# A change to a kernel

A Trainium2 kernel in raw Bass for eight cores. Each change is traced through the code before it is run; then its result is given, and at the end why.

## The inputs

From the reference program:

~~~python
D_MODEL = 1024
BATCH = 8
SEQ = 4096
DEPTH = 2
N_EVEN = (DEPTH + 1) // 2
N_ODD = DEPTH // 2
D_A = D_MODEL // 2
CONV_WIDTH = 31
CONV_PAD = CONV_WIDTH // 2
N_POOL = 4
POOL_WINDOWS = (2, 4, 8, 16)
D_B = D_MODEL // 2
G_POOL = D_B // N_POOL
N_FOURIER = 4
D_C = D_MODEL // 2
H_C = D_C // N_FOURIER
N_SGU = 4
D_D = D_MODEL // 2
H_D = D_D // N_SGU
CHUNK = 128
D_IN_EVEN = 2 * D_A + D_B
D_IN_ODD = D_C + 2 * D_D
D_MIX = D_A + D_B
D_FF = ((8 * D_MODEL // 3 + 255) // 256) * 256
EPS = 1e-6
kernel_name = "hybrid_conv_pool_fourier_sgu_encoder"
def setup_inputs(seed: int = 0) -> dict:
    key = jax.random.key(seed)
    ks = jax.random.split(key, 24)
    f32 = jnp.float32
    nrm = lambda k, shape, scale: jax.random.normal(k, shape, f32) * scale
    return {
        'x': jax.random.normal(ks[0], (BATCH, SEQ, D_MODEL), f32),
        'mix_norm_g': 1.0 + nrm(ks[1], (DEPTH, D_MODEL), 0.02),
        'ffn_norm_g': 1.0 + nrm(ks[2], (DEPTH, D_MODEL), 0.02),
        'ev_w_in': nrm(ks[3], (N_EVEN, D_MODEL, D_IN_EVEN), D_MODEL ** -0.5),
        'ev_conv_w': nrm(ks[4], (N_EVEN, CONV_WIDTH, D_A), CONV_WIDTH ** -0.5),
        'ev_conv_b': nrm(ks[5], (N_EVEN, D_A), 0.02),
        'ev_ln_g': 1.0 + nrm(ks[6], (N_EVEN, D_A), 0.02),
        'ev_ln_b': nrm(ks[7], (N_EVEN, D_A), 0.02),
        'ev_pool_w': nrm(ks[8], (N_EVEN, N_POOL, G_POOL, G_POOL), G_POOL ** -0.5),
        'ev_pool_scale': 1.0 + nrm(ks[9], (N_EVEN, N_POOL, G_POOL), 0.02),
        'ev_w_out': nrm(ks[10], (N_EVEN, D_MIX, D_MODEL), D_MIX ** -0.5),
        'od_w_in': nrm(ks[11], (N_ODD, D_MODEL, D_IN_ODD), D_MODEL ** -0.5),
        'od_fourier_w': nrm(ks[12], (N_ODD, N_FOURIER, H_C, H_C), H_C ** -0.5),
        'od_v_ln_g': 1.0 + nrm(ks[13], (N_ODD, N_SGU, H_D), 0.02),
        'od_v_ln_b': nrm(ks[14], (N_ODD, N_SGU, H_D), 0.02),
        'od_spatial_w': nrm(ks[15], (N_ODD, N_SGU, CHUNK, CHUNK), CHUNK ** -0.5),
        'od_spatial_b': 1.0 + nrm(ks[16], (N_ODD, N_SGU, CHUNK), 0.02),
        'od_w_out': nrm(ks[17], (N_ODD, D_MIX, D_MODEL), D_MIX ** -0.5),
        'ffn_w_gate': nrm(ks[18], (DEPTH, D_MODEL, D_FF), D_MODEL ** -0.5),
        'ffn_w_up': nrm(ks[19], (DEPTH, D_MODEL, D_FF), D_MODEL ** -0.5),
        'ffn_w_down': nrm(ks[20], (DEPTH, D_FF, D_MODEL), D_FF ** -0.5),
        'final_norm_g': 1.0 + nrm(ks[21], (D_MODEL,), 0.02),
    }
~~~

## The kernel

This version passes the check below. Parts that the changes do not touch are left out, as marked.

~~~python
import numpy as np
from contextlib import ExitStack
import concourse.bass as bass
import concourse.mybir as mybir
from concourse.bass_utils import run_bass_kernel_spmd
F32 = mybir.dt.float32
BF16 = mybir.dt.bfloat16
AF = mybir.ActivationFunctionType
ALU = mybir.AluOpType
S = 4096
D = 1024
DFF = 2816
NT = S // 128
NJ = DFF // 128
EPS = 1e-6
NSLOT = 4
class Eng:
    def __init__(self, es, nc, eng, name):
        self.e = eng
        self.name = name
        self.sem = es.enter_context(nc.semaphore("es_" + name))
        self.cnt = 0
        self.seen = {}
    def wait(self, sem, val):
        k = id(sem)
        if self.seen.get(k, 0) >= val:
            return
        self.e.wait_ge(sem, val)
        self.seen[k] = val
    def sig(self, ins):
        self.cnt += 1
        ins.then_inc(self.sem, 1)
        return (self.sem, self.cnt)
class Dep:
    def __init__(self):
        self.w = {}
        self.r = {}
        self.key = None
        self.dead = False
def put(d, ev):
    k = id(ev[0])
    if k not in d or d[k][1] < ev[1]:
        d[k] = ev
class K:
    def __init__(self, es, nc):
# ... lines 46 to 53 left out
        self.ps = es.enter_context(nc.psum_tensor("ps", [128, 8, 512], F32))
        self.psd = [Dep() for _ in range(8)]
# ... lines 56 to 63 left out
    def take(self, key, lo, hi):
        d = Dep()
        d.key = key
        for (l, h, o) in self.spans:
            if l < hi and lo < h:
                o.dead = True
                for ev in list(o.w.values()) + list(o.r.values()):
                    put(d.r, ev)
        self.spans.append((lo, hi, d))
        return d
    def buf(self, name, off, shape, dt, n=None):
        sz = 2 if dt == BF16 else 4
        fs = int(np.prod(shape)) * sz
        self.uid += 1
        assert self.base + off + fs * (n or 1) <= self.end, name
        full = [128] + ([n] if n else []) + list(shape)
        t = self.nc.alloc_sbuf_tensor_at("%s_%d" % (name, self.uid), full, dt, offset=self.base + off,
                                          align_bytes=16)
        deps = []
        old = list(self.spans)
        for i in range(n or 1):
            lo, hi = off + i * fs, off + (i + 1) * fs
            d = Dep()
            d.key = (name, i)
            for (l, h, o) in old:
                if l < hi and lo < h:
                    o.dead = True
                    for ev in list(o.w.values()) + list(o.r.values()):
                        put(d.r, ev)
            self.spans.append((lo, hi, d))
            deps.append(d)
        return t, (deps if n else deps[0])
    def lazy(self, name, off, shape, dt, n, parts=None):
        fs = int(np.prod(shape)) * (2 if dt == BF16 else 4)
        self.uid += 1
        t = self.nc.alloc_sbuf_tensor_at("%s_%d" % (name, self.uid), [128, n] + list(shape), dt,
                                         offset=self.base + off, align_bytes=16)
        return t, Lazy(self, name, off, fs, parts)
    def split(self, d, n):
        out = []
        lo, hi = [(l, h) for (l, h, o) in self.spans if o is d][0]
        for i in range(n):
            x = Dep()
            x.key = d.key + (i,)
            x.r = dict(d.r)
            self.spans.append((lo, hi, x))
            out.append(x)
        return out
    def _pre(self, eng, reads, writes, addw=()):
        assert not any(d.dead for d in list(reads) + list(writes) + list(addw)), "bytes given away"
        for d in reads:
            for ev in d.w.values():
                eng.wait(*ev)
        for d in writes:
            for ev in list(d.w.values()) + list(d.r.values()):
                eng.wait(*ev)
        for d in addw:
            for ev in d.r.values():
                eng.wait(*ev)
    def _post(self, ev, reads, writes, addw=()):
        for d in reads:
            put(d.r, ev)
        for d in writes:
            d.w = {id(ev[0]): ev}
            d.r = {}
        for d in addw:
            put(d.w, ev)
    def op(self, eng, fn, reads=(), writes=(), addw=()):
        self._pre(eng, reads, writes, addw)
        ev = eng.sig(fn(eng.e))
        self._post(ev, reads, writes, addw)
        return ev
    def mm(self, mms, reads=(), writes=(), addw=()):
        self._pre(self.pe, reads, writes, addw)
        extra = []
        ins = None
        for m in mms:
            o, l, r, st, sp = m[:5]
            if len(m) > 5:
                self._pre(self.pe, m[5], ())
                extra += m[5]
            ins = self.nc.tensor.matmul(o, lhsT=l, rhs=r, start=st, stop=sp)
        ev = self.pe.sig(ins)
        self._post(ev, list(reads) + extra, writes, addw)
        return ev
    def dma(self, q, pairs, reads=(), writes=(), addw=(), own=None, transpose=False):
        self._pre(q, reads, writes, addw)
        own = own or (list(writes) + list(addw))[0]
        key = (q.name, own.key)
        if key not in self.dmas:
            self.nsem += 1
            self.dmas[key] = [self.es.enter_context(self.nc.semaphore("ds%d" % self.nsem)), 0]
        s = self.dmas[key]
        for (o, i) in pairs:
            ins = q.e.dma_start(out=o, in_=i, transpose=True) if transpose else q.e.dma_start(out=o, in_=i)
            s[1] += 16
            ins.then_inc(s[0], 16)
        ev = (s[0], s[1])
        self._post(ev, reads, writes, addw)
        return ev
    def banks(self, n=1):
        if n == 2 and self.bank_ptr % 2:
            self.bank_ptr += 1
        b = self.bank_ptr % self.nb
        self.bank_ptr += n
        return b
    def barrier(self):
        evs = [(e.sem, e.cnt) for e in self.engs if e.cnt] + [tuple(s) for s in self.dmas.values()]
        for e in self.engs:
            for ev in evs:
                e.wait(*ev)
class Lazy:
    def __init__(self, k, name, off, fs, parts):
        self.k, self.name, self.off, self.fs, self.parts = k, name, off, fs, parts
        self.d = {}
    def __getitem__(self, i):
        if i not in self.d:
            d = self.k.take((self.name, i), self.off + i * self.fs, self.off + (i + 1) * self.fs)
            self.d[i] = self.k.split(d, self.parts) if self.parts else d
        return self.d[i]
KB = 1024
NAT = 16 * (np.arange(128) % 8) + np.arange(128) // 8
def runs(a, n=512):
    a = np.asarray(a).reshape(128, -1, n)
    return np.ascontiguousarray(a.transpose(1, 0, 2))
def make_consts():
# ... lines 190 to 209 left out
    c["mask"] = np.tile(np.eye(8), (16, 1)).astype(np.float32)
# ... lines 211 to 227 left out
IN_SHAPES = {
# ... lines 229 to 246 left out
def run_pipeline(n, stages, extra=None):
    mx = max(sk for sk, _ in stages)
    for i in range(n + mx):
        for sk, fn in stages:
            t = i - sk
            if 0 <= t < n:
                fn(t)
        if extra is not None:
            extra(i)
def build():
    nc = bass.Bass("TRN2", target_bir_lowering=False)
    T = {n: nc.dram_tensor(n, s, F32, kind="ExternalInput").ap() for n, s in IN_SHAPES.items()}
    out = nc.dram_tensor("out", [NT, 128, D], F32, kind="ExternalOutput").ap()
    xres = nc.dram_tensor("xres", [NT, 128, D], F32, kind="Internal").ap()
    xr1 = nc.dram_tensor("xr1", [NT, 128, D], F32, kind="Internal").ap()
    xnat = nc.dram_tensor("xnat", [NT, 128, D], F32, kind="Internal").ap()
    hdr = nc.dram_tensor("hdr", [NT, 128, D], BF16, kind="Internal").ap()
    pdr = nc.dram_tensor("pdr", [NT, 128, 512], BF16, kind="Internal").ap()
    by_phase = lambda a: a.rearrange("(f t) (q p) d -> f p (t q) d", f=2, p=16)
    cdr = nc.dram_tensor("cdr", [S, 512], BF16, kind="Internal").ap()
    with ExitStack() as es:
        k = K(es, nc)
        pe, act, dve, pool, sp = k.engs
        ps, psd = k.ps, k.psd
        BIG, d_BIG1 = k.buf("BIG", 0, [8, 128], BF16, NT)
        dB = [k.split(d, 2) for d in d_BIG1]
# ... lines 273 to 287 left out
        def rr(key, n):
            i = rrc.get(key, 0)
            rrc[key] = i + 1
            return i % n
        def load_gbc(idx, off, psum):
            t, d = k.buf("gbc", off, [D], F32)
            k.dma(sp, [(t[:], T["norm_g"][idx])], writes=[d])
            if not psum:
                o, wr = t[:], [d]
            else:
                o, wr = ps[:, 6:8, :].rearrange("p b n -> p (b n)"), [psd[6], psd[7]]
            return (o, wr), lambda: k.op(dve, lambda e: e.tensor_scalar(
                out=o, in0=t[:], scalar1=float(np.sqrt(D)), scalar2=None, op0=ALU.mult), reads=[d], writes=wr)
        class Ring:
            def __init__(self, slots):
                self.s = slots
                self.n = 0
            def next(self):
                self.n += 1
                return self.s[(self.n - 1) % len(self.s)]
        def ring(name, off, shape, dt, n):
            t, d = k.buf(name, off, shape, dt, n)
            return Ring([(t[:, i], d[i]) for i in range(n)])
        def rstd(o, i, wide, reads, d):
            m = i.shape[-1]
            ec = epsd[:] if wide else cst_[:, 1, 0:m]
            k.op(pool, lambda e: e.tensor_tensor(out=o, in0=i, in1=ec, op=ALU.add), reads=reads + [d_epsd, d_cst_],
                 writes=[d])
            k.op(pool, lambda e: e.tensor_tensor(out=o, in0=o, in1=cst_[:, 0, 0:m], op=ALU.pow), writes=[d])
        class Norm:
            def __init__(self, gbc, hb):
                self.gbc, self.d_gbc = gbc or (None, None)
                self.hb = hb
                self.st = {}
            def stat(self, t, ap, dep):
                s = rr("ss", 8)
                h, d_h = self.hb.next()
                self.st[t] = [s, ap, dep, h, d_h]
                k.op(act, lambda e: e.activation(out=h, in_=ap, func=AF.Square, accum_out=ssb[:, s, :]),
                     reads=[dep], writes=[d_h, d_ss[s]])
                rstd(ssb[:, s, :], ssb[:, s, :], True, [], d_ss[s])
            def scale(self, t):
                s, ap, dep, h, d_h = self.st[t]
                k.op(dve, lambda e: e.scalar_tensor_tensor(out=h, in0=ap, scalar=ssb[:, s, :],
                                                           in1=self.gbc, op0=ALU.mult, op1=ALU.mult),
                     reads=[dep, d_ss[s]] + self.d_gbc, writes=[d_h])
            def tr(self, t):
                h, d_h = self.st[t][3:]
                k.dma(sp, [(BIG[:, t, :, :], h)], reads=[d_h], writes=dB[t], transpose=True)
            def tr_pe(self, t, ident, d_ident, eng=1):
                h, d_h = self.st[t][3:]
                b = k.banks(2)
                pv = ps[:, b:b + 2, :].rearrange("p b (k q) -> p (b k) q", q=128)
                k.mm([(pv[:, kk, :], h[:, kk * 128:(kk + 1) * 128], ident[:], True, True) for kk in range(8)],
                     reads=[d_h, d_ident], writes=[psd[b], psd[b + 1]])
                evac(eng, BIG[:, t, :, :], pv, [psd[b], psd[b + 1]], dB[t])
            def store(self, t):
                h, d_h = self.st[t][3:]
                k.dma(sp, [(by_phase(hdr)[t // 16, t % 16], h)], reads=[d_h], addw=[d_hdr[t // 16]], own=d_h)
        def dma_runs(q, o, i, **kw):
            return k.dma(q, [(o.rearrange("p (b n) -> p b n", n=512), i.rearrange("b p n -> p b n"))], **kw)
        def h_tr(t):
            k.dma(sp, [(BIG[:, t, :, :], hdr[t])], reads=[d_hdr[t // 16]], writes=dB[t], transpose=True)
        def evac(which, o, i, reads, writes=(), addw=()):
            if which == 0:
                k.op(act, lambda e: e.activation(out=o, in_=i, func=AF.Copy), reads=reads, writes=writes, addw=addw)
            else:
                k.op(dve, lambda e: e.tensor_copy(out=o, in_=i), reads=reads, writes=writes, addw=addw)
        def load_w_in(name, off):
            w, d = k.buf("w_in", off, [8, 512], BF16, 3)
            for i in range(3):
                k.dma(pool, [(w[:, i, :, :], T[name][i].rearrange("k p n -> p k n"))], writes=[d[i]])
            return w, d
        def load_w_out(name, off):
            w, d = k.buf("w_out", off, [D], BF16, 8)
            for i in (4, 6, 0, 2):
                dma_runs(pool, w[:, i:i + 2, :].rearrange("p k n -> p (k n)"),
                         T[name][i:i + 2].rearrange("k b p n -> (k b) p n"), writes=d[i:i + 2])
            return w, d
        class Weights:
            def __init__(self, l, off):
                self.l = l
                self.n = 0
                self.w, self.d = k.buf("wgu", off, [2, 8, 128], BF16, NSLOT)
            def fetch(self, upto):
                while self.n < min(upto, 4 * NJ):
                    s = self.n % NSLOT
                    dma_runs(pool, self.w[:, s].rearrange("p a b c -> p (a b c)"), T["ffn_wgu"][self.l, self.n % NJ],
                             writes=[self.d[s]])
                    self.n += 1
        class OutProj:
            def __init__(self, nrm, wo, d_wo, src, src_dep, dst, dst_dep, xr):
                self.nrm, self.wo, self.d_wo = nrm, wo, d_wo
                self.src, self.src_dep, self.dst, self.dst_dep = src, src_dep, dst, dst_dep
                self.xr = xr
                self.st = {}
            def load(self, t):
                x, d = self.xr.next()
                self.st[t] = [x, d, None]
                k.dma(sp, [(x, self.src(t))], reads=[self.src_dep[t]] if self.src_dep else [], writes=[d])
            def mm(self, t, part=None):
                if self.st[t][2] is None:
                    self.st[t][2] = k.banks(2)
                b = self.st[t][2]
                order = (4, 5, 6, 7, 0, 1, 2, 3)
                sel = order if part is None else order[4 * part:4 * part + 4]
                hs = [0, 1] if part is None else [part]
                for nh in range(2):
                    k.mm([(ps[:, b + nh, :], BIG[:, t, kk, :], self.wo[:, kk, nh * 512:(nh + 1) * 512], kk == 4, kk == 3,
                           [self.d_wo[kk]]) for kk in sel],
                         reads=[dB[t][0 if h else 1] for h in hs],
                         **({"addw": [psd[b + nh]]} if part == 1 else {"writes": [psd[b + nh]]}))
            def add(self, t):
                x, d, b = self.st[t]
                k.op(dve, lambda e: e.tensor_tensor(out=x, in0=x, in1=ps[:, b:b + 2, :].rearrange("p b n -> p (b n)"),
                                                    op=ALU.add), reads=[psd[b], psd[b + 1]], writes=[d])
                k.dma(sp, [(self.dst[t], x)], reads=[d], writes=[self.dst_dep[t]], own=d)
                self.nrm.stat(t, x, d)
        def ffn(l, W, op, nrm, gfin, xr, src, src_dep, bg=None, pre_down3=None, bgd=None, wdt=None, wd_at=None, pro=None):
# ... lines 407 to 410 left out
            for c in range(4):
                st = {}
                def up(j, tg):
                    s = (c * NJ + j) % NSLOT
                    t0 = c * 8 + tg * 4
# ... lines 416 to 427 left out
                def s_load(i):
                    t = c * 8 + i
                    x, d = xr.next()
                    st[i] = [x, d, None]
                    k.dma(sp, [(x, src[t])], reads=[src_dep[t]], writes=[d])
                def s_mm(i):
                    b = k.banks(2)
                    st[i][2] = b
                    for nh in range(2):
                        k.mm([(ps[:, b + nh, :], gT[:, j, i * 128:(i + 1) * 128], wd[:, j, nh * 512:(nh + 1) * 512],
                               j == 0, j == NJ - 1, [d_gT2[j][i // 4], d_wd[j]]) for j in range(NJ)],
                             writes=[psd[b + nh]])
# ... lines 440 to 539 left out
        def x_at(t):
            return (xin2[:, t - 4], d_xin2[t - 4]) if 4 <= t < 8 else (xin[:, t % 4], d_xin[t % 4])
# ... lines 542 to 546 left out
        w_in, d_w1 = k.buf("w_in", 108 * KB, [8, 512], BF16, 3)
        WP, WA, WG = 0, 1, 2
        d_w = [k.split(d, 2) for d in d_w1]
# ... lines 550 to 555 left out
        def n_load(t):
            x, d = x_at(t)
            k.dma(sp, [(x, T["x"][t])], reads=[] if t < 2 else d_w[WP] if t < 6 else [d_w[WA][0]], writes=[d])
        for t in range(1, 8):
            n_load(t)
        b = k.banks(1)
        k.mm([(ps[:, b, :], warm[:, 0:128], warm[:], True, True) for _ in range(26)], reads=[d_warm], writes=[psd[b]])
        hb3, hb2 = ring("hb", 148 * KB, [D], BF16, 3), ring("hb2", 98 * KB, [D], BF16, 2)
        nrm = Norm(gbc0, Ring(hb3.s + hb2.s))
        UTP = 288
# ... lines 566 to 577 left out
        def late_consts(t):
            if t == 5:
                dma_runs(pool, band[:].rearrange("p a b c -> p (a b c)"), T["band"], writes=[d_band])
            if t == 9:
                dma_runs(pool, wsh[:].rearrange("p a b -> p (a b)"), T["ev_conv"], writes=[d_wsh])
            if t == 12:
                k.dma(pool, [(maskf[:], T["mask"])], writes=[d_mask])
                k.dma(pool, [(brow[0:1, :], T["ev_conv_b"])], writes=[d_brow])
                k.dma(pool, [(pwT[:], T["ev_pool_wT"])], writes=[d_pwT])
                k.dma(act, [(evec[:], T["ev_vec"])], writes=[d_evec])
                for v in (0, 272):
                    k.op(pool, lambda e: e.memset(UT[:, :, :, v:v + 16], 0.0), addw=[x for d in d_UT for x in d])
        def n_stat(t):
            nrm.stat(t, *x_at(t))
        def n_tr(t):
            if t < 8:
                nrm.tr_pe(t, ident, d_ident)
            else:
                nrm.tr(t)
        def p_proj(t):
            b = k.banks(1)
            k.mm([(ps[:, b, :], BIG[:, t, kk, :], w_in[:, WP, kk, :], kk == 0, kk == 7) for kk in range(8)],
                 reads=d_w[WP] + dB[t], writes=[psd[b]])
            r = rr("pst", 2)
            evac(0, pst[:, r, :], ps[:, b, :], [psd[b]], [d_pst[r]])
            k.dma(act, [(by_phase(pdr)[t // 16, t % 16], pst[:, r, :])], reads=[d_pst[r]], addw=[d_pdr[t // 16]],
                  own=d_pst[r])
        def ag(t):
            hf, p = divmod(t, 16)
            bl = []
            for w in (WG, WA):
                b = k.banks(1)
                bl.append(b)
                k.mm([(ps[:, b, :], BIG[:, t, kk, :], w_in[:, w, kk, :], kk == 0, kk == 7) for kk in range(8)],
                     reads=d_w[w] + dB[t], writes=[psd[b]])
            s = rr("sg", 2)
            k.op(act, lambda e: e.activation(out=sg[:, s, :], in_=ps[:, bl[0], :], func=AF.Sigmoid),
                 reads=[psd[bl[0]]], writes=[d_sg[s]])
            k.op(dve, lambda e: e.tensor_tensor(out=U[:, hf, :, p, :],
# ... lines 617 to 619 left out
        def ag_half(t, h):
            bl = []
            for w in (WG, WA):
                b = k.banks(1)
                bl.append(b)
                k.mm([(ps[:, b, 0:256], BIG[:, t, kk, :], w_in[:, w, kk, 256 * h:256 * h + 256], kk == 0, kk == 7)
                      for kk in range(8)], reads=[d_w[w][h]] + dB[t], writes=[psd[b]])
            s = rr("sg", 2)
            k.op(act, lambda e: e.activation(out=sg[:, s, 0:256], in_=ps[:, bl[0], 0:256], func=AF.Sigmoid),
                 reads=[psd[bl[0]]], writes=[d_sg[s]])
            k.op(dve, lambda e: e.tensor_tensor(out=U[:, 0, 32 * h:32 * h + 32, t, :],
# ... lines 631 to 633 left out
        def u_tr(hf, i):
            k.dma(sp, [(UT[:, i, :, 16 + 128 * hf:144 + 128 * hf],
                        U[:, hf, 8 * i:8 * i + 8, :, :].rearrange("q g p c -> q (g p c)"))],
                  reads=[d_U[hf]], addw=[d_UT[i][hf]], transpose=True)
        def pool_bank(tg, g):
            b = k.banks(1)
            mms = []
            rd = {}
            for ti in range(4):
                t = tg * 4 + ti
                srcs = []
                if t > 0:
                    srcs.append((t - 1, 3))
                srcs.append((t, 1 if t == 0 else (2 if t == NT - 1 else 0)))
                if t < NT - 1:
                    srcs.append((t + 1, 4))
                for si, (tt, v) in enumerate(srcs):
                    mms.append((ps[:, b, ti * 128:(ti + 1) * 128], p_at(tt)[0][:, g * 128:(g + 1) * 128],
                                band[:, g, v, :], si == 0, si == len(srcs) - 1))
                    rd[tt] = p_at(tt)[1]
            k.mm(mms, reads=[d_band] + list(rd.values()), writes=[psd[b]])
            f = tg // 4
            q0 = (tg % 4) * 32
            evac(g % 2, BIG[:, 16 * f:16 * f + 16, 4 + g, q0:q0 + 32].rearrange("p o (t q) -> p o t q", t=4),
                 ps[:, b, :].rearrange("p (t o q) -> p o t q", t=4, q=8),
                 [psd[b]], addw=[dB[t][1] for t in range(16 * f, 16 * f + 16)])
        pbuf = {}
        def p_at(t):
            return pbuf[t]
        def p_load(lo, hi, off):
            t_, d_ = k.buf("p_sb%d" % lo, off, [512], BF16, hi - lo)
            for t in range(lo, hi):
                pbuf[t] = (t_[:, t - lo], d_[t - lo])
            for t in range(lo, hi, 4):
                n = min(4, hi - t)
                k.dma(sp, [(t_[:, t - lo:t - lo + n], pdr[t:t + n].rearrange("t p d -> p t d"))],
                      reads=[d_pdr[t // 16], d_pdr[(t + n - 1) // 16]], writes=d_[t - lo:t - lo + n])
# ... lines 671 to 678 left out
        def norm_step():
            i = ni[0]
            ni[0] += 1
            if 8 <= i + 2 < NT:
                n_load(i + 2)
            if 0 <= i - 3 < NT:
                n_tr(i - 3)
            if 0 <= i - 1 < NT:
                nrm.scale(i - 1)
            if i < NT:
                n_stat(i)
        for fn, t in jobs:
            if fn == p_proj:
                while ni[0] < min(t + 5 if t < 6 else t + 8, NT + 3):
                    norm_step()
            fn(t)
            if fn == ag:
                late_consts(t)
            if fn == ag and 16 <= t < 24:
                u_tr(0, t - 16)
            if fn == ag and t == 25:
                p_load(0, 15, 132 * KB)
        W0, d_W0 = k.buf("Wc", 96 * KB, [4, 48, 8], BF16)
# ... lines 702 to 709 left out
        def wgen(i):
            w = Wc[i % 2]
            k.op(dve, lambda e: e.tensor_tensor(
                out=w[:].rearrange("p g j c -> p (g j) c"),
                in0=wsh[:, 4 * i:4 * i + 4, :].rearrange("p g j -> p (g j)").unsqueeze(2).to_broadcast([128, 192, 8]),
                in1=maskf[:].unsqueeze(1).to_broadcast([128, 192, 8]), op=ALU.mult),
                reads=[d_wsh, d_mask], writes=[d_Wc[i % 2]])
        def conv(i):
            for blk in range(2):
                b = k.banks(1)
                mms = [(ps[:, b, :], onesr[0:1, :].to_broadcast([1, 128]),
                        brow[0:1, 32 * i:32 * i + 32].rearrange("o (g c) -> o g c", c=8).unsqueeze(2)
                        .to_broadcast([1, 4, 16, 8]), True, False)]
                for gl in range(4):
                    for dq in range(3):
                        c0 = 15 + dq + 128 * blk
                        mms.append((ps[:, b, gl * 128:(gl + 1) * 128], UT[:, i // 2, 4 * (i % 2) + gl, c0:c0 + 128],
                                    Wc[i % 2][:, gl, dq * 16:(dq + 1) * 16, :], False,
                                    gl == 3 and dq == 2))
                k.mm(mms, reads=[d_brow, d_onesr, d_Wc[i % 2], d_UT[i // 2][0], d_UT[i // 2][1]], writes=[psd[b]])
                evac(0, z[blk][:, :, 32 * i:32 * i + 32].rearrange("q o (g c) -> q g o c", c=8),
                     ps[:, b, :].rearrange("q (g o c) -> q g o c", g=4, c=8), [psd[b]], addw=d_z[blk])
# ... lines 732 to 735 left out
        def ln_stat(n):
            t0, t1 = groups[n]
            r = n % 2
            for t in range(t0, t1):
                k.op(dve, lambda e: e.bn_stats(out=bst[:, 0, t - t0, :], in_=z[t // 16][:, t % 16, :]),
                     reads=[d_z[t // 16][t % 16]], addw=[d_bst[0]])
            for i in range(t1 - t0):
                k.op(dve, lambda e: e.bn_aggr(out=mv[:, r, i, :], in_=bst[:, 0, i, :]), reads=[d_bst[0]],
                     addw=[d_mv[r]])
            m = t1 - t0
            rstd(rs[:, r, 0, 0:m], mv[:, r, 0:m, 1], False, [d_mv[r]], d_rs[r])
        def ln_norm(n):
# ... lines 748 to 753 left out
            for t in range(t0, t1):
                if t < 16:
                    v, d_v = vn.next()
                else:
                    v, d_v = vn_at(t)
                k.op(act, lambda e: e.activation(out=v, in_=z[t // 16][:, t % 16, :], func=AF.Identity,
                                                 scale=rs[:, r, 0, t - t0:t - t0 + 1],
                                                 bias=rs[:, r, 1, t - t0:t - t0 + 1]),
# ... lines 762 to 764 left out
        def vn_at(t):
            return (BIG[:, t + 1, 0:4, :].rearrange("p c q -> p (c q)"), dB[t + 1][0]) if t < NT - 1 else vn31
        def vn_tr(t):
            v, d_v = vn_at(t)
            k.dma(sp, [(BIG[:, t, 0:4, :], v)], reads=[d_v], writes=[dB[t][0]], transpose=True)
        lnv = {}
        LN_PE = 8
        def ln_silu(n):
            t0, t1 = groups[n]
            if n < LN_PE:
                b = k.banks(2)
                for t in range(t0, t1):
                    v, d_v = lnv[t]
                    k.mm([(ps[:, b + t - t0, c * 128:(c + 1) * 128], v[:, c * 128:(c + 1) * 128], ident[:], True, True)
                          for c in range(4)], reads=[d_v, d_ident], writes=[psd[b + t - t0]])
                for c in range(4):
                    k.op(act, lambda e: e.activation(out=BIG[:, t0:t1, c, :], in_=ps[:, b:b + 2, c * 128:(c + 1) * 128],
                                                     func=AF.Silu, scale=evec[:, 0, c:c + 1], bias=evec[:, 1, c:c + 1]),
                         reads=[d_evec, psd[b], psd[b + 1]], addw=[dB[t][0] for t in range(t0, t1)])
                return
            for c in range(4):
                k.op(act, lambda e: e.activation(out=BIG[:, t0:t1, c, :], in_=BIG[:, t0:t1, c, :], func=AF.Silu,
                                                 scale=evec[:, 0, c:c + 1], bias=evec[:, 1, c:c + 1]),
                     reads=[d_evec], writes=[dB[t][0] for t in range(t0, t1)])
        def wfold(g):
            b = k.banks(2)
            for nh in range(2):
                k.mm([(ps[:, b + nh, :], pwT[:, g, :], wo[:, 4 + g, nh * 512:(nh + 1) * 512], True, True)],
                     reads=[d_pwT, d_wo[4 + g]], writes=[psd[b + nh]])
            for nh in range(2):
                evac(nh, wo[:, 4 + g, nh * 512:(nh + 1) * 512], ps[:, b + nh, :], [psd[b + nh]],
                     **({"writes": [d_wo[4 + g]]} if nh == 0 else {"addw": [d_wo[4 + g]]}))
        wgen(0)
        wgen(1)
        for tg in range(8):
            for g in range(4):
                pool_bank(tg, g)
        z0, d_z0 = k.buf("z0", 64 * KB, [512], F32, 16)
        z1, d_z1 = k.buf("z1", 120 * KB, [512], F32, 16)
# ... lines 804 to 830 left out
        def prologue(op, npre, loaded, feed):
# ... lines 832 to 837 left out
            for t in range(npre):
                op.mm(t, 0)
            feed(-1)
            def scale(t):
                op.nrm.scale(t)
                if t + len(op.xr.s) < 8:
                    op.load(t + len(op.xr.s))
                if t < 3:
                    op.nrm.tr(t)
            for i in range(7):
                op.mm(i, 1 if i < npre else None)
                if i >= 5:
                    op.nrm.tr_pe(i - 2, ident, d_ident, 0)
# ... lines 851 to 854 left out
            def pro(j, after):
# ... lines 856 to 861 left out
                if j == 0:
                    op.mm(7)
                    op.add(7)
                if j == 2:
# ... lines 866 to 894 left out
        k.nb = 8
        k.op(act, lambda e: e.activation(out=silw[:, 0:2], in_=silw[:, 0:2], func=AF.Silu), writes=[d_silw])
        pro = prologue(op, 2, 2, feed0)
        hbr = ring("hb", 196 * KB, [D], BF16, 2)
# ... lines 899 to 901 left out
        def pre1():
            w1["w"], w1["d"] = load_w_in("od_w_in", 160 * KB)
        def bg0(c, j):
            if c == 2 and 3 <= j < 19:
                h_tr(j - 3)
            if c:
                return
# ... lines 909 to 925 left out
        def bgd0(c, i):
            if c == 0:
                for t in range(16 + 3 * (i - 1), min(19 + 3 * (i - 1), NT)):
                    if t >= 16:
                        vn_tr(t)
                if i >= 5 and i % 2 == 1 and i < 9:
                    ln_silu(8 + (i - 5) // 2)
                if i >= 9:
                    ln_silu(8 + i - 7)
        ffn(0, Wf, op, nrm2, None, xr, xres, d_xres, bg0, pre1, bgd=bgd0, wd_at=wd_at, pro=pro)
        w_in, d_w = w1["w"], w1["d"]
        k.nb = 8
        cst, d_cst = k.buf("cst", 144 * KB, [512], BF16, 4)
        d_cdr = Dep()
        ctm, d_ctm = k.buf("ctm", 64 * KB, [32, 512], BF16)
        gcs, d_gcs = k.buf("gcs", 96 * KB, [2, 32, 128], BF16)
        m3, d_m3 = k.buf("m3", 112 * KB, [4, 6, 128], BF16)
        vln, d_vln = k.buf("vln", 118 * KB, [512], F32)
        o = 122 * KB
        swT, d_swT = k.buf("swT", o, [4, 128], BF16)
        fw, d_fw = k.buf("fw", o + 1024, [4, 128], BF16)
        cs128, d_cs = k.buf("cs128", o + 2048, [2, 128], BF16)
        f32m, d_f32 = k.buf("f32m", o + 2560, [128], BF16)
        sbrow, d_sbrow = k.buf("sbrow", o + 2816, [512], BF16)
        blT, d_blT = k.buf("blT", o + 3840, [128], BF16)
        sel8, d_sel8 = k.buf("sel8", o + 4096, [512], BF16)
        sb8, d_sb8 = k.buf("sb8", o + 5120, [512], BF16)
        onesc, d_onesc = k.buf("onesc", o - 2048, [8], BF16)
        vt, d_vt = k.buf("vt", 128 * KB, [512], F32, 8)
        uT, d_uT = k.buf("uT", 184 * KB, [4, 512], BF16, 3)
        d_uT4 = [k.split(d, 4) for d in d_uT]
        vn, d_vn = k.buf("vn", 196 * KB, [512], BF16, 6)
        bst, d_bst = k.buf("bst", sm, [4, 6], F32, 4)
        mv, d_mv = k.buf("mv", sm + 384, [4, 4, 2], F32, 2)
        rs, d_rs = k.buf("rs", sm + 640, [2, 4, 4], F32, 2)
        d_rs4 = [k.split(d, 4) for d in d_rs]
        k.op(dve, lambda e: e.memset(onesc[:], 1.0), writes=[d_onesc])
        def od_consts(i):
            if i == 10:
                k.dma(pool, [(cs128[:], T["cs128"])], writes=[d_cs])
                k.dma(pool, [(fw[:], T["od_fourier_w"])], writes=[d_fw])
                k.dma(pool, [(f32m[:], T["f32m"])], writes=[d_f32])
            if i == 13:
                k.dma(pool, [(swT[:], T["od_spatial_wT"])], writes=[d_swT])
                k.dma(pool, [(sel8[0:8, :], T["sel8"])], writes=[d_sel8])
                k.dma(pool, [(sb8[0:8, :], T["od_spatial_b"])], writes=[d_sb8])
                k.dma(pool, [(blT[0:8, :], T["od_vln_b"])], writes=[d_blT])
                k.dma(act, [(vln[:], T["od_vln"])], writes=[d_vln])
        def c_proj(t):
            b = k.banks(1)
            k.mm([(ps[:, b, :], BIG[:, t, kk, :], w_in[:, 0, kk, :], kk == 0, kk == 7) for kk in range(8)],
                 reads=[d_w[0]] + dB[t], writes=[psd[b]])
            evac(0, cst[:, t % 4, :], ps[:, b, :], [psd[b]], [d_cst[t % 4]])
            k.dma(act, [(cdr[t * 128:(t + 1) * 128, :], cst[:, t % 4, :])], reads=[d_cst[t % 4]], addw=[d_cdr],
                  own=d_cst[t % 4])
        for t in range(16):
            c_proj(t)
            h_tr(16 + t)
            od_consts(t)
        sc = 1.0 / np.sqrt(4096.0 * 128.0)
        def od_setup():
            for h in range(4):
                b = k.banks(1)
                k.mm([(ps[:, b, 0:128], cs128[:, 0, :], fw[:, h, :], True, True),
                      (ps[:, b, 128:256], cs128[:, 1, :], fw[:, h, :], True, True)],
                     reads=[d_cs, d_fw], writes=[psd[b]])
                for sl, src_, sgn in ((0, 0, 1), (1, 1, -1), (2, 1, 1), (3, 0, 1), (4, 1, -1), (5, 0, -1)):
                    k.op(act, lambda e: e.activation(out=m3[:, h, sl, :], in_=ps[:, b, src_ * 128:(src_ + 1) * 128],
                                                     func=AF.Copy, scale=float(sgn * sc)),
                         reads=[psd[b]], addw=[d_m3])
            b = k.banks(1)
            k.mm([(ps[0:8, b, :], onesc[:], swT[:], True, True)], reads=[d_onesc, d_swT], writes=[psd[b]])
            k.op(dve, lambda e: e.tensor_tensor(out=sbrow[0:8, :], in0=ps[0:8, b, :], in1=sel8[0:8, :], op=ALU.mult),
                 reads=[psd[b], d_sel8], writes=[d_sbrow])
            k.op(dve, lambda e: e.tensor_tensor(out=sbrow[0:8, :], in0=sbrow[0:8, :], in1=sb8[0:8, :], op=ALU.add),
                 reads=[d_sb8], writes=[d_sbrow])
        def u_proj(tg):
            r = tg % 3
            for c in range(4):
                b = k.banks(1)
                k.mm([(ps[:, b, :], w_in[:, 1, kk, c * 128:(c + 1) * 128], BIG[:, 4 * tg:4 * tg + 4, kk, :], kk == 0,
                       kk == 7) for kk in range(8)],
                     reads=[d_w[1]] + [x for t in range(4 * tg, 4 * tg + 4) for x in dB[t]], writes=[psd[b]])
                k.op(act, lambda e: e.activation(out=uT[:, r, c, :], in_=ps[:, b, :], func=AF.Gelu),
                     reads=[psd[b]], writes=[d_uT4[r][c]])
        def v_proj(t):
            b = k.banks(1)
            k.mm([(ps[:, b, :], BIG[:, t, kk, :], w_in[:, 2, kk, :], kk == 0, kk == 7) for kk in range(8)],
                 reads=[d_w[2]] + dB[t], writes=[psd[b]])
            k.op(act, lambda e: e.activation(out=vt[:, t % 8, :], in_=ps[:, b, :], func=AF.Gelu),
                 reads=[psd[b]], writes=[d_vt[t % 8]])
        def v_stat(t):
            tg, ti = divmod(t, 4)
            r = tg % 2
            for h in range(4):
                k.op(dve, lambda e: e.bn_stats(out=bst[:, ti, h, :], in_=vt[:, t % 8, h * 128:(h + 1) * 128]),
                     reads=[d_vt[t % 8]], addw=[d_bst[ti]])
            for h in range(4):
                k.op(dve, lambda e: e.bn_aggr(out=mv[:, r, ti, h, :], in_=bst[:, ti, h, :]),
                     reads=[d_bst[ti]], addw=[d_mv[r]])
        def v_rs1(t):
            tg, ti = divmod(t, 4)
            r = tg % 2
            rstd(rs[:, r, 0, ti], mv[:, r, ti, :, 1], False, [d_mv[r]], d_rs4[r][ti])
        def v_norm(t):
            tg, ti = divmod(t, 4)
            r = tg % 2
            for h in range(4):
                k.op(dve, lambda e: e.tensor_scalar(out=vt[:, t % 8, h * 128:(h + 1) * 128],
                                                    in0=vt[:, t % 8, h * 128:(h + 1) * 128],
                                                    scalar1=mv[:, r, ti, h, 0:1], scalar2=rs[:, r, 0, ti, h:h + 1],
                                                    op0=ALU.subtract, op1=ALU.mult),
                     reads=[d_vt[t % 8], d_mv[r], d_rs4[r][ti]], writes=[d_vt[t % 8]])
            k.op(pool, lambda e: e.tensor_tensor(out=vn[:, t % 6, :], in0=vt[:, t % 8, :], in1=vln[:],
                                                 op=ALU.mult), reads=[d_vt[t % 8], d_vln], writes=[d_vn[t % 6]])
        def sv(t):
            tg, ti = divmod(t, 4)
            r = tg % 3
            b = k.banks(1)
            mms = [(ps[:, b, :], blT[0:8, :], sbrow[0:8, :], True, False)]
            for h in range(4):
                mms.append((ps[:, b, h * 128:(h + 1) * 128], vn[:, t % 6, h * 128:(h + 1) * 128], swT[:, h, :], False,
                            h == 3))
            k.mm(mms, reads=[d_vn[t % 6], d_swT, d_sbrow, d_blT], writes=[psd[b]])
            k.op(dve, lambda e: e.tensor_tensor(out=BIG[:, t, 4:8, :], in0=ps[:, b, :].rearrange("p (h q) -> p h q", h=4),
                                                in1=uT[:, r, :, ti * 128:(ti + 1) * 128], op=ALU.mult),
                 reads=[psd[b]] + d_uT4[r], writes=[dB[t][1]])
        nev = [0]
        fev = [(0, 0)]
        def ev2(o, i, reads, writes=(), addw=()):
            nev[0] += 1
            evac(fev[0][nev[0] % 2], o, i, reads, writes, addw)
        def f_s1(h, gs=range(0, 32, 4)):
            for g0 in gs:
                b = k.banks(1)
                k.mm([(ps[:, b, i * 128:(i + 1) * 128],
                       ctm[:, g0 + i, h * 128:(h + 1) * 128],
                       f32m[:], True, True) for i in range(4)],
                     reads=[d_ctm, d_f32], writes=[psd[b]])
                ev2(A[:, :, g0 * 4:(g0 + 4) * 4].rearrange("p r (i j) -> p i r j", i=4),
                    ps[:, b, :].rearrange("p (i r j) -> p i r j", i=4, j=4), [psd[b]], [d_A[g0 // 4]])
        def f_mix(h, bs=range(0, 32, 2)):
            for b0 in bs:
                b = k.banks(1)
                mms = []
                for i in range(2):
                    f = b0 + i
                    o = ps[:, b, i * 256:(i + 1) * 256]
                    fr = f if f <= 16 else 32 - f
                    one = f in (0, 16)
                    mms.append((o, A[:, fr, :], m3[:, h, 0:2, :], True, one))
                    if not one:
                        mms.append((o, A[:, 16 + fr, :], m3[:, h, 2:4, :] if f < 16 else m3[:, h, 4:6, :], False, True))
                k.mm(mms, reads=d_A + [d_m3], writes=[psd[b]])
                ev2(Y[:, b0 // 2], ps[:, b, :].rearrange("p (b d) -> p b d", b=2), [psd[b]], [d_Y[b0 // 2]])
        def f_gcs(h):
            for b0 in range(0, 32, 4):
                b = k.banks(1)
                mms = []
                for i in range(4):
                    y = Y[:, (b0 + i) // 2, i % 2, :]
                    mms.append((ps[:, b, i * 128:(i + 1) * 128], y[:, 0:128], gcs[:, 0, b0 + i, :], True, False))
                    mms.append((ps[:, b, i * 128:(i + 1) * 128], y[:, 128:256], gcs[:, 1, b0 + i, :], False, True))
                k.mm(mms, reads=[d_Y[b0 // 2], d_Y[b0 // 2 + 1], d_gcs], writes=[psd[b]])
                ov = BIG[:, :, h, :].rearrange("d t (a b) -> d t a b", b=32)[:, :, :, b0:b0 + 4]
                ev2(ov, ps[:, b, :].rearrange("d (b t a) -> d t a b", b=4, a=4), [psd[b]],
                    addw=[dB[t][0] for t in range(NT)])
        def f_first(n):
            if n < 4:
                f_s1(0, range(8 * n, 8 * n + 8, 4))
            else:
                f_mix(0, range(8 * (n - 4), 8 * (n - 4) + 8, 2))
        def f_gcs_part(h, b0):
            b = k.banks(1)
            mms = []
            for i in range(4):
                y = Y[:, (b0 + i) // 2, i % 2, :]
                mms.append((ps[:, b, i * 128:(i + 1) * 128], y[:, 0:128], gcs[:, 0, b0 + i, :], True, False))
                mms.append((ps[:, b, i * 128:(i + 1) * 128], y[:, 128:256], gcs[:, 1, b0 + i, :], False, True))
            k.mm(mms, reads=[d_Y[b0 // 2], d_Y[b0 // 2 + 1], d_gcs], writes=[psd[b]])
            ov = BIG[:, :, h, :].rearrange("d t (a b) -> d t a b", b=32)[:, :, :, b0:b0 + 4]
            ev2(ov, ps[:, b, :].rearrange("d (b t a) -> d t a b", b=4, a=4), [psd[b]],
                addw=[dB[t][0] for t in range(NT)])
        for i in range(NT):
            if i == 4:
                od_setup()
            if i == 8:
                for t in range(16, NT):
                    c_proj(t)
                k.dma(sp, [(ctm[:].rearrange("p g c -> p (g c)"), cdr.rearrange("(p g) c -> p (g c)", g=32))],
                      reads=[d_cdr], writes=[d_ctm])
                A, d_A1 = k.buf("A", 160 * KB, [32, 128], BF16)
                d_A = k.split(d_A1, 8)
                Y, d_Y = k.buf("Y", 144 * KB, [2, 256], BF16, 16)
            if i in (12, 14):
                dma_runs(pool, gcs[:, (i - 12) // 2].rearrange("p a b -> p (a b)"), T["gcs"][(i - 12) // 2],
                         **{"writes" if i == 12 else "addw": [d_gcs]})
            if i % 4 == 0:
                u_proj(i // 4)
            v_proj(i)
            if i >= 5:
                sv(i - 5)
            if i >= 14 and i % 2 == 0 and i < 30:
                f_first((i - 14) // 2)
            if i >= 1:
                v_stat(i - 1)
                v_rs1(i - 1)
            if i >= 3:
                v_norm(i - 3)
        v_stat(NT - 1)
        v_rs1(NT - 1)
        v_norm(NT - 3)
        v_norm(NT - 2)
        for n in range(8):
            f_gcs_part(0, 4 * n)
            if n in (0, 2, 4):
                sv(NT - 5 + n // 2)
            if n == 0:
                v_norm(NT - 1)
        sv(NT - 2)
        fev[0] = (0, 1)
        f_s1(1)
        sv(NT - 1)
        wo, d_wo = load_w_out("od_w_out", 168 * KB)
        gbc3, gscale3 = load_gbc(3, 202 * KB, True)
        f_mix(1)
        k.nb = 6
        for h in range(1, 4):
            if h < 3:
                f_s1(h + 1)
            f_gcs(h)
            if h < 3:
                f_mix(h + 1)
            if h == 1:
                gscale3()
                wdt = k.lazy("wd", 108 * KB, [D], BF16, NJ)
                for j in range(10, 18):
                    dma_runs(pool, wdt[0][:, j, :], T["ffn_wd"][1, j], writes=[wdt[1][j]])
            if h == 2:
                xpt, d_xpt = k.buf("xp", 72 * KB, [D], F32, 4)
                for i in range(4):
                    k.dma(sp, [(xpt[:, i], xnat[i])], reads=[d_xnat[0]], writes=[d_xpt[i]])
        Wf = Weights(1, 152 * KB)
        xr3, d_xr3 = k.buf("xr", 184 * KB, [D], F32, 3)
        slots = [(xr3[:, i], d_xr3[i]) for i in range(3)]
        xr = Ring(slots)
        xpro = Ring([(xpt[:, i], d_xpt[i]) for i in range(4)] + slots)
        hbp = ring("hbp", 88 * KB, [D], BF16, 4)
        op = OutProj(Norm(gbc3, hbp), wo, d_wo, lambda t: xnat[t], [d_xnat[t // 16] for t in range(NT)], xr1, d_xr1,
                     xpro)
        def feed1(i):
            if i in (0, 3):
                Wf.fetch(2 + 2 * (i // 3))
            if i == 99:
                op.nrm.hb = hbr
        pro = prologue(op, 0, 4, feed1)
        hbr = ring("hb", 196 * KB, [D], BF16, 2)
        gfin, gsf = load_gbc(4, 200 * KB, False)
        def bg1(c, j):
            if c == 0 and j == 14:
                gsf()
        ffn(1, Wf, op, None, gfin, xr, xr1, d_xr1, bg1, wdt=wdt,
# ... lines 1188 to 1190 left out
def _rep(v, n=128):
    return np.ascontiguousarray(np.broadcast_to(np.asarray(v, np.float32).reshape(1, -1), (n, v.size)))
# ... lines 1193 to 1197 left out
    def win(w, order):
        v = f(w)[0].reshape(8, 128, 3, 512)[:, :, order]
        return np.ascontiguousarray(v.transpose(2, 0, 1, 3))
# ... lines 1201 to 1230 left out
_NC_CACHE = {}
# ... lines 1232 to 1246 left out
~~~

## The check

Each version is built for the chip and then run in the instruction-level simulator with its race detector on. The run must end, and the outputs must be finite and agree with the reference within bounds. A version can fail by a data race, a semaphore race, a deadlock, NaN or inf, wrong values, a read of memory that it has not written, or a refusal by the build. The simulator fills memory that was never written with NaN and refuses most reads of bytes that still belong to an earlier tile.

## Change 1, to the kernel above

~~~diff
--- before.py
+++ after.py
@@ -978,10 +978,6 @@
             evac(0, cst[:, t % 4, :], ps[:, b, :], [psd[b]], [d_cst[t % 4]])
             k.dma(act, [(cdr[t * 128:(t + 1) * 128, :], cst[:, t % 4, :])], reads=[d_cst[t % 4]], addw=[d_cdr],
                   own=d_cst[t % 4])
-        for t in range(16):
-            c_proj(t)
-            h_tr(16 + t)
-            od_consts(t)
         sc = 1.0 / np.sqrt(4096.0 * 128.0)
         def od_setup():
             for h in range(4):
@@ -999,15 +995,14 @@
                  reads=[psd[b], d_sel8], writes=[d_sbrow])
             k.op(dve, lambda e: e.tensor_tensor(out=sbrow[0:8, :], in0=sbrow[0:8, :], in1=sb8[0:8, :], op=ALU.add),
                  reads=[d_sb8], writes=[d_sbrow])
-        def u_proj(tg):
+        def u_quarter(tg, c):
             r = tg % 3
-            for c in range(4):
-                b = k.banks(1)
-                k.mm([(ps[:, b, :], w_in[:, 1, kk, c * 128:(c + 1) * 128], BIG[:, 4 * tg:4 * tg + 4, kk, :], kk == 0,
-                       kk == 7) for kk in range(8)],
-                     reads=[d_w[1]] + [x for t in range(4 * tg, 4 * tg + 4) for x in dB[t]], writes=[psd[b]])
-                k.op(act, lambda e: e.activation(out=uT[:, r, c, :], in_=ps[:, b, :], func=AF.Gelu),
-                     reads=[psd[b]], writes=[d_uT4[r][c]])
+            b = k.banks(1)
+            k.mm([(ps[:, b, :], w_in[:, 1, kk, c * 128:(c + 1) * 128], BIG[:, 4 * tg:4 * tg + 4, kk, :], kk == 0,
+                   kk == 7) for kk in range(8)],
+                 reads=[d_w[1]] + [x for t in range(4 * tg, 4 * tg + 4) for x in dB[t]], writes=[psd[b]])
+            k.op(act, lambda e: e.activation(out=uT[:, r, c, :], in_=ps[:, b, :], func=AF.Gelu),
+                 reads=[psd[b]], writes=[d_uT4[r][c]])
         def v_proj(t):
             b = k.banks(1)
             k.mm([(ps[:, b, :], BIG[:, t, kk, :], w_in[:, 2, kk, :], kk == 0, kk == 7) for kk in range(8)],
@@ -1106,27 +1101,38 @@
             ov = BIG[:, :, h, :].rearrange("d t (a b) -> d t a b", b=32)[:, :, :, b0:b0 + 4]
             ev2(ov, ps[:, b, :].rearrange("d (b t a) -> d t a b", b=4, a=4), [psd[b]],
                 addw=[dB[t][0] for t in range(NT)])
+        sv_next = [0]
+        def sv_upto(n):
+            while sv_next[0] < n:
+                sv(sv_next[0])
+                sv_next[0] += 1
+        for i in range(8):
+            c_proj(i)
+            h_tr(16 + i)
         for i in range(NT):
-            if i == 4:
+            if i == 14:
                 od_setup()
-            if i == 8:
-                for t in range(16, NT):
-                    c_proj(t)
+            if i < 8:
+                c_proj(8 + i)
+                h_tr(24 + i)
+            elif i < 16:
+                c_proj(2 * i)
+                c_proj(2 * i + 1)
+            od_consts(i)
+            if i == 15:
                 k.dma(sp, [(ctm[:].rearrange("p g c -> p (g c)"), cdr.rearrange("(p g) c -> p (g c)", g=32))],
                       reads=[d_cdr], writes=[d_ctm])
                 A, d_A1 = k.buf("A", 160 * KB, [32, 128], BF16)
                 d_A = k.split(d_A1, 8)
                 Y, d_Y = k.buf("Y", 144 * KB, [2, 256], BF16, 16)
-            if i in (12, 14):
-                dma_runs(pool, gcs[:, (i - 12) // 2].rearrange("p a b -> p (a b)"), T["gcs"][(i - 12) // 2],
-                         **{"writes" if i == 12 else "addw": [d_gcs]})
-            if i % 4 == 0:
-                u_proj(i // 4)
+            if i in (16, 18):
+                dma_runs(pool, gcs[:, (i - 16) // 2].rearrange("p a b -> p (a b)"), T["gcs"][(i - 16) // 2],
+                         **{"writes" if i == 16 else "addw": [d_gcs]})
+            u_quarter(i // 4, i % 4)
             v_proj(i)
-            if i >= 5:
-                sv(i - 5)
-            if i >= 14 and i % 2 == 0 and i < 30:
-                f_first((i - 14) // 2)
+            sv_upto(i - 4)
+            if i >= 20 and i % 2 == 0:
+                f_first((i - 20) // 2)
             if i >= 1:
                 v_stat(i - 1)
                 v_rs1(i - 1)
@@ -1134,18 +1140,20 @@
                 v_norm(i - 3)
         v_stat(NT - 1)
         v_rs1(NT - 1)
+        f_first(6)
         v_norm(NT - 3)
+        sv_upto(NT - 4)
+        f_first(7)
         v_norm(NT - 2)
+        v_norm(NT - 1)
+        sv_upto(NT - 3)
         for n in range(8):
             f_gcs_part(0, 4 * n)
-            if n in (0, 2, 4):
-                sv(NT - 5 + n // 2)
-            if n == 0:
-                v_norm(NT - 1)
-        sv(NT - 2)
+            if n in (1, 4):
+                sv_upto(sv_next[0] + 1)
         fev[0] = (0, 1)
         f_s1(1)
-        sv(NT - 1)
+        sv_upto(NT)
         wo, d_wo = load_w_out("od_w_out", 168 * KB)
         gbc3, gscale3 = load_gbc(3, 202 * KB, True)
         f_mix(1)
~~~

### Trace

**Step 1. The hunks.**
- Hunk 1 removes the preliminary loop of sixteen trips of `c_proj(t)`, `h_tr(16 + t)`, `od_consts(t)`. It touches `cst`, `cdr`, `BIG[16..31]`, and the constant tiles `cs128`, `fw`, `f32m`, `swT`, `sel8`, `sb8`, `blT`, `vln`.
- Hunk 2 turns `u_proj(tg)` into `u_quarter(tg, c)`: one bank, one quarter of `uT[:, tg % 3]`.
- Hunk 3 adds `sv_next`/`sv_upto` and a preliminary loop of eight trips, moves `od_setup` from trip 4 to trip 14, spreads `c_proj` over trips 0 to 15, and calls `od_consts(i)` inside the main loop. The `ctm` load and the `A`/`Y` buffers go to trip 15, `gcs` to trips 16 and 18, `f_first` to trips 20 and up.
- Hunk 4 reorders the tail: `f_first(6)`, `f_first(7)`, the last `v_norm` calls and the last `sv` calls.

**Step 2. Are all of `c_proj` and `h_tr` still issued, and before their readers?**
The new first loop gives `c_proj` 0..7 and `h_tr` 16..23. Trips 0..7 give `c_proj(8 + i)` = 8..15 and `h_tr(24 + i)` = 24..31. Trips 8..15 give `c_proj(2 * i)` and `c_proj(2 * i + 1)`: 16, 17 at trip 8 and 30, 31 at trip 15. All 32 appear once. `c_proj(16)` at trip 8 follows `h_tr(16)`, and its `reads` of `dB[t]` make PE wait for that DMA. The `ctm` load stands after `c_proj(31)` in trip 15 and reads `d_cdr`, which every store joined through `addw=[d_cdr]`. Complete.

**Step 3. Does `A` take bytes still wanted?**
`A` is [32, 128] BF16, 8 KiB at 160 KB, exactly `w_in` slot 0 (8 × 512 × 2 bytes). The only reader of `d_w[0]` is `c_proj`, whose last call precedes `k.buf("A", ...)` in trip 15. `u_quarter` reads `d_w[1]` and `v_proj` `d_w[2]`, at 168 and 176 KB. `Y` covers 144 to 160 KB and kills `cst`, also finished by then. `buf` copies the old readers' and writers' events into the new `d.r`, so the first writes wait. No fault here.

**Step 4. Does `sv(t)` find all four quarters of `uT`, and is any `BIG` slice overwritten too early?**
At trip i, `sv_upto(i - 4)` runs through `sv(i - 5)`. For t = i − 5, the last quarter of its group was issued at trip 4·(t // 4) + 3, at most t + 3 = i − 2. Example: trip 5 issues `sv(0)`, and group 0's quarters came at trips 0..3. Middle: trip 20 issues `sv(15)`, with group 3 at trips 12..15. `sv(t)` writes `BIG[:, t, 4:8]`, which the quarters read; those reads are already in `dB[t][1]`, so the write waits. `c_proj(t)` and `v_proj(t)` also precede it. Reuse of a `uT` slot: `u_quarter(tg, 0)` at trip 4·tg follows `sv(4·tg - 9)`, issued at trip 4·tg − 4. Closed by `writes=[d_uT4[r][c]]`.

**Step 5. The rings `vn` and `vt`.**
`v_norm(t)` at trip t + 3 writes `vn` slot t % 6, last read by `sv(t - 6)` at trip t − 1. In the tail, `v_norm(29)` takes slot 5 (tile 23 is done), `v_norm(30)` slot 0 (24), `v_norm(31)` slot 1 (25). Trip 31 ends with `sv(26)`, so all three are free. `sv(27)` and `sv(28)` follow in the tail, `sv(29)` at n = 1, `sv(30)` at n = 4, `sv(31)` through `sv_upto(NT)`. Each tile appears once, after its `v_norm`.

**Step 6. Where are the constants read first, now that `od_consts` runs in the main loop?**
`od_consts` acts at `i == 10` and `i == 13`. Previously those trips belonged to a loop wholly before the main loop, so every load preceded main trip 0 in program order. Now `i` is the main index. Values by trip:
- Trip 10 loads `cs128`, `fw`, `f32m`.
- Trip 13 loads `swT`, `sel8`, `sb8`, `blT`, and `vln` through `k.dma(act, [(vln[:], T["od_vln"])], writes=[d_vln])`.
- Trip 14 runs `od_setup`, the only writer of `sbrow` and `m3`.

For the Fourier readers: `f_first(0)` at trip 20 reads `f32m` from trip 10, and `f_mix(0)` begins at `f_first(4)`, trip 28, with `m3` from trip 14 and `gcs` later still. `od_setup` at trip 14 follows both groups of loads. These are in order.

The spatial path is another matter. Is `vln` written before `v_norm(0)`? `if i >= 3: v_norm(i - 3)` issues `v_norm(0)` at trip 3, whose Pool operation has `in1=vln[:]` and `reads=[d_vt[t % 8], d_vln]`. The load comes at trip 13, ten trips later in program order.

**Step 7. Could the dependency code make that read wait anyway?**
`_pre` does `for d in reads: for ev in d.w.values(): eng.wait(*ev)`. At trip 3 `d_vln.w` is empty, because `buf` puts inherited events only in `d.r`. So no wait for a load that has not been issued. The operation is issued at once when `vt` is ready. At trip 13 the DMA has `writes=[d_vln]` and waits for the readers in `d.r`, so the load is actually forced to land after `v_norm(0)` through `v_norm(9)`, which trips 3 to 12 issued. The order is fixed the wrong way round; it is not a race with that load.

**Step 8. The same question for `sv`.**
`sv(0)` at trip 5 takes `blT[0:8, :]`, `sbrow[0:8, :]` and `swT[:, h, :]`. `swT` and `blT` come at trip 13, `sbrow` at trip 14. So `sv(0)` through `sv(7)` (trips 5..12) precede all three, and `sv(8)` at trip 13 still precedes `sbrow`, because `od_setup` stands at trip 14. Before the change `od_setup` at trip 4 closed this; its move to 14 and the move of the loads each open it.

**Step 9. What do the bytes hold then?**
`vln` at 118 KB, `swT` at 122 KB, and `sbrow`, `blT` just above were laid over regions earlier phases used (`z1` began at 120 KB; parts of the first `ffn` that hold its weights are left out). No write to the new tiles has happened, so the bytes either belong to an earlier tile or were never written. The simulator refuses the former and fills the latter with NaN. Were the read let through, the gate for tiles 0 to 9 would be wrong or NaN, but the refusal comes at the read itself.

**Step 10. Remaining places.**
`u_quarter` keeps the operands of the old body. `f_first` takes 0..5 at trips 20..30, then 6 and 7 in the tail, before `f_gcs_part(0, 0)`. `f_s1(1)` rewrites `A` under `writes=[d_A[g0 // 4]]` after `f_mix(0)`. No second fault in these.

**Step 11. Weighing.**
One fault is certain on every schedule: Pool reads `vln` in `v_norm(0)` at trip 3 while its load is issued at trip 13; `sv(0)` at trip 5 then reads `blT`, `sbrow` and `swT` equally unwritten. Nothing in `_pre` closes it, and the build has no check that a dependency has a writer: only `d.dead` is asserted, and these are live. Old garbage showing as NaN or as wrong values is a later consequence. The forecast is that the run stops at a read of bytes that their tile has not yet written.

Verdict before the run: it reads memory that it has not written, or goes out of bounds (chance of passing: 2 in 100).

### Result

The version read memory that it had not written, or went out of bounds.

~~~text
RuntimeError: Attempt to read data for sbuf tensor vln_53_12761 (id: 58) accessed memory that's potentially conflicting with
  - wd_44_3919 (line 99, 
~~~

## Trying a fix

Steps 6 and 8 found it: `vln_53_12761` is the tile that `v_norm(0)` reads at trip 3, before its load at trip 13, so its bytes still belong to `wd_44_3919`. Line 99 goes with `wd`; the message is cut there. The constants for `sv(0)` need the same cure.

~~~diff
--- before.py
+++ after.py
@@ -1110,6 +1110,7 @@
             c_proj(i)
             h_tr(16 + i)
+            od_consts(6 + i)
         for i in range(NT):
-            if i == 14:
+            if i == 4:
                 od_setup()
             if i < 8:
@@ -1119,5 +1120,4 @@
                 c_proj(2 * i)
                 c_proj(2 * i + 1)
-            od_consts(i)
             if i == 15:
                 k.dma(sp, [(ctm[:].rearrange("p g c -> p (g c)"), cdr.rearrange("(p g) c -> p (g c)", g=32))],
~~~

The arguments 6 to 13 reach both load groups once, at preliminary trips 4 and 7, before `v_norm(0)`. `od_setup` at trip 4 then precedes `sv(0)` at trip 5, and every reader waits for a recorded write. No space is added, and the setup still takes five banks. The earlier loads wait for events inherited from older tiles, all already issued. Left-out lines or a fault hidden in the new `c_proj` order remain the risk, judged small. Chance of passing: 92 in 100.

The patched version passed the check.

The run confirms that the patched version passes the check; it was not run on a chip. It cures the fault: the loads, and `od_setup` at trip 4, now precede the readers. It gives up two parts of the change, the constant loads inside the main loop and `od_setup` at trip 14. No run tested the `od_setup` hunk alone. That `v_norm(0)` made the refused read is likely, since the message names no instruction.

## Why change 1 failed

The deciding rule, that a reader waits only for writes already issued, comes from the code: `_pre` takes a read's waits from `d.w`. The refusal is the check's. Before the change the preliminary loop issued all the constant loads ahead of main trip 0, and `od_setup` at trip 4 stood ahead of `sv(0)`. On a chip (not run) the same instruction stream would multiply by leftover `wd` bytes, so harm follows from the code.

The trace in hindsight. The forecast was right by the right cause. Steps 6 and 7 decided it, and both hold. Step 9 left open whether the bytes belonged to an earlier tile or were never written, as the lines that place `wd` are left out; for `vln` the message settles it as an earlier tile. The second fault, which step 8 found in `sv(0)`, was not reached in the failing run.

To carry over. When a setup loop is folded into a main loop and its index changes meaning, or a setup step is moved to a later trip, compare the trip at which each constant is loaded or computed with the trip of its first reader, because in this code a reader waits only for writes already issued.
